# A change to a kernel

A Trainium2 kernel in Tile. Each change is traced through the code before it is run; then its result is given, and at the end why.

## The inputs

From the reference program:

~~~python
D_MODEL = 1024
BATCH = 1
SEQ = 1024
DEPTH = 1
DEC_BATCH = 8
DEC_SEQ = 8
PAST_LEN = 8192
PAGE_SIZE = 128
MIX_WIDTH = D_MODEL // 2
HEAD_SIZE = 64
N_HEADS = MIX_WIDTH // HEAD_SIZE
D_DECAY_LORA = 64
D_AAA_LORA = 64
D_MV_LORA = 32
D_GATE_LORA = 128
POOL_WIDTH = D_MODEL // 2
POOL_WINDOWS = (2, 4, 8, 16)
N_POOL_GROUPS = len(POOL_WINDOWS)
POOL_GROUP = POOL_WIDTH // N_POOL_GROUPS
POOL_BUF = max(POOL_WINDOWS) - 1
D_FF = 4 * D_MODEL
N_BRANCHES = 2
RWKV_COLS = 3 * MIX_WIDTH + D_DECAY_LORA + D_AAA_LORA + D_GATE_LORA
IN_COLS = RWKV_COLS + POOL_WIDTH + N_BRANCHES * D_MODEL
RWKV_SPLITS = (MIX_WIDTH, 2 * MIX_WIDTH, 3 * MIX_WIDTH,
               3 * MIX_WIDTH + D_DECAY_LORA, 3 * MIX_WIDTH + D_DECAY_LORA + D_AAA_LORA)
NORM_EPS = 1e-6
GN_EPS = 64e-5
kernel_name = "rwkv7_pool_gated_hybrid_step"
V_NAMES = ("v0", "v1", "v2")
~~~

The reference program's inputs, by name, type and shape:

~~~text
x_prompt: float32 [1, 1024, 1024]
x_sample: float32 [8, 8, 1024]
state_shift: float32 [1, 8, 1792]
state_pool: float32 [1, 8, 15, 512]
state_wkv: float32 [1, 8, 8, 64, 64]
c_prompt: float32 [1, 1024]
c_sample: float32 [8, 1024]
w_ada_mix: float32 [1, 1024, 3072]
b_ada_mix: float32 [1, 3072]
norm_mix: float32 [1, 1024]
w_in: float32 [1, 1024, 4352]
mu_shift: float32 [1, 1792]
w0: float32 [1, 512]
w2: float32 [1, 64, 512]
a0: float32 [1, 512]
a2: float32 [1, 64, 512]
g2: float32 [1, 128, 512]
v0: float32 [0, 512]
v1: float32 [0, 512, 32]
v2: float32 [0, 32, 512]
k_k: float32 [1, 512]
k_a: float32 [1, 512]
r_k: float32 [1, 8, 64]
ln_w: float32 [1, 512]
ln_b: float32 [1, 512]
pool_w: float32 [1, 4, 128, 128]
pool_scale: float32 [1, 512]
w_br_rwkv: float32 [1, 512, 1024]
w_br_pool: float32 [1, 512, 1024]
w_out: float32 [1, 1024, 1024]
w_ada_mlp: float32 [1, 1024, 3072]
b_ada_mlp: float32 [1, 3072]
norm_mlp: float32 [1, 1024]
w_ff1: float32 [1, 1024, 4096]
w_ff2: float32 [1, 4096, 1024]
norm_final: float32 [1024]
~~~

## The kernel

This version passes the check below. Parts that the changes do not touch are left out, as marked.

~~~python
import math
from contextlib import ExitStack
import numpy as np
import concourse.bass as bass
import concourse.tile as tile
from concourse import mybir
F32 = mybir.dt.float32
F32R = mybir.dt.float32r
BF16 = mybir.dt.bfloat16
AF = mybir.ActivationFunctionType
ALU = mybir.AluOpType
AX = mybir.AxisListType
PSUM = bass.MemoryType.PSUM
DRAM = bass.MemoryType.DRAM
P = 128
# ... lines 16 to 68 left out
        self.pace, self.on = pace, False
        self.busy = {"vector": [], "scalar": [], "gpsimd": [], "sync": []}
        self.seen, self.slots, self.table = {}, {}, 0
# ... lines 72 to 76 left out
        p0, p1, lo, hi = self.region(ap)
# ... lines 78 to 93 left out
        self.slots[ap.tensor.name] = (free,)
    def free(self, key, bufs, k=1):
# ... lines 96 to 159 left out
    def tile(self, *a, **kw):
        t = self.pool.tile(*a, **kw)
        if self.c.on and kw.get("tag") and kw["tag"] not in self.free:
            self.c.new(kw["tag"], kw["bufs"], t)
        return t
class Need:
    def __init__(self, k, aps, banks, wait, spare, slack):
        self.k, self.aps, self.banks, self.wait, self.spare, self.slack = k, aps, banks, wait, spare, slack
    def at(self):
# ... lines 169 to 171 left out
class Room:
    wait = 0
    def __init__(self, k, eng, ns):
        self.k, self.eng, self.ns = k, eng, ns
    def at(self):
# ... lines 177 to 179 left out
class Either:
    def __init__(self, pace, live):
        self.pace, self.live = pace, live
# ... lines 183 to 186 left out
    def at(self):
        return min(self.when(x[1]) for x in self.live)
    @property
    def wait(self):
        return min([getattr(x[1], "wait", 0) for x in self.live if self.ok(x[1])] or [0])
    def __call__(self):
        return any(self.ok(x[1]) for x in self.live)
class Pace:
# ... lines 195 to 197 left out
    def run(self, back, fore=(), until=lambda: False):
        live = {i: 0.0 for i in range(len(fore))}
        since, stuck, idle = {}, 0, False
        busy = True
        while (live or busy) and not until():
            for i in sorted(live):
                r = live[i]
                if r() if callable(r) else r <= self.t:
                    since.setdefault(i, self.t)
                    if busy and not idle and not self.split() and self.t - since[i] < getattr(r, "wait", 0):
                        continue
                    del since[i]
                    idle = False
                    try:
                        r = next(fore[i])
                        live[i] = r if callable(r) else self.t + r
                    except StopIteration:
                        del live[i]
                    break
            else:
                r = "idle"
                if busy:
                    try:
                        r = next(back)
                    except StopIteration:
                        busy = False
                idle = r == "idle"
                if idle and live:
                    x = [r.at() if hasattr(r, "at") else r for r in live.values() if hasattr(r, "at") or not callable(r)]
                    was, self.t = self.t, max([self.t] + [min(x)] if x else [self.t])
                    stuck = stuck + 1 if self.t == was else 0
                    if stuck > 1000:
                        raise RuntimeError(str((self.t, x, live)))
class Job:
    def __init__(self, halves, begin=None, chunks=None, tags=("mm", "mm", "mm"), after=None, xs=None):
        self.halves, self.begin, self.chunks, self.tags, self.after, self.xs = halves, begin, chunks or CH, tags, after, xs
        self.hold = None
class Unit:
    def __init__(self, w, go, after=None):
        self.w, self.go, self.after = w, go, after
class K:
# ... lines 239 to 242 left out
        self.pace = Pace()
# ... lines 244 to 248 left out
        self.done = set()
        self.p2 = None
    def nm(self, s):
        self.n += 1
        return f"{s}_{self.n}"
# ... lines 254 to 259 left out
    def mm(self, out, lhsT, rhs, **kw):
        n, mode = math.prod(rhs.shape[1:]), tuple(32 if v <= 32 else 64 if v <= 64 else 128 for v in (lhsT.shape[0], math.prod(lhsT.shape[1:])))
        if mode != self.mode:
            self.pace.t += 150 if self.clocks.on else 200
        self.mode = mode
        if self.clocks.on:
            self.pace.t = max(self.pace.t, self.clocks.ready(lhsT, rhs), self.clocks.touch(out, False) if kw.get("start") else 0.0)
        self.pace.t += n / 2.4 + 14 if rhs.dtype == F32R else self.took(n, mode)
        self.product(out, lhsT, rhs)
        return self.nc.tensor.matmul(out, lhsT, rhs, **kw)
# ... lines 270 to 284 left out
    def need(self, *aps, banks=("w",), wait=1000, spare=300, slack=0):
        return Need(self, aps, banks, wait, spare, slack)
# ... lines 287 to 299 left out
        wp, x = (self.p2, "x") if self.deep and n % 4 > 1 else (self.wp, "")
        raw = self.wp.tile([P, 512], F32, tag="wraw", bufs=WB[0], name=self.nm("wraw"))
        nc.sync.dma_start(raw, src)
        hi = wp.tile([P, 512], F32R, tag="whi" + x, bufs=WB[1], name=self.nm("whi"))
# ... lines 304 to 309 left out
        raw = self.wp.tile([P, 512], F32, tag="wraw", bufs=WB[0], name=self.nm("wraw"))
# ... lines 311 to 316 left out
        self.mm(ps, w[0], xh, start=first, stop=False, **kw)
        self.mm(ps, w[0], xl, start=False, stop=False, **kw)
        self.mm(ps, w[1], xh, start=False, stop=last, **kw)
    def ps(self, tag):
        return self.pp.tile([P, 512], F32, tag=tag, bufs=self.pb[tag], name=self.nm(tag))
# ... lines 322 to 367 left out
    def row(self, pool, tag, bufs, dt=F32, w=NT):
# ... lines 369 to 386 left out
        ps = self.ps("wc")
# ... lines 388 to 400 left out
        po = self.ps("wc")
# ... lines 402 to 428 left out
            ps = self.ps("wc")
# ... lines 430 to 466 left out
    def start(self, st, order):
# ... lines 468 to 496 left out
        back = self.stream(None, order)
# ... lines 498 to 529 left out
    def rwkv_cols(self, b, act=None, tags=("mm", "mm", "mm")):
        nc = self.nc
        S = {}
        dst = self.d_x[b]
        def begin():
            px = S["px"] = self.px()
            pv = S["pv"] = px[:, 1025:1097].rearrange("p (q t) -> p q t", t=9)
# ... lines 537 to 544 left out
        def after():
            px, pv = S["px"], S["pv"]
# ... lines 547 to 549 left out
            s = self.pxp.tile([P, 64], F32, tag="ds", bufs=1, name=self.nm("ds"))
# ... lines 551 to 565 left out
        S = {}
# ... lines 567 to 569 left out
        return Job(self.w_in(b), begin, after=lambda: nc.sync.dma_start(dst, S["th"][:, :NT]), xs=self.hx_rows)
    def pool_cols(self, g):
        nc = self.nc
        S = {}
# ... lines 574 to 585 left out
        def after():
            px, ext = S["px"], S["ext"]
            ev = ext.rearrange("p (q t) -> p q t", t=23)
            pn = self.pxp.tile([P, 9, 15], F32, tag="pn", bufs=1, name=self.nm("pn"))
            nc.gpsimd.tensor_copy(pn[:, 0, :], px[:, NPR:NPR + 15])
            nc.gpsimd.tensor_copy(pn[:, 1:9, :], ev[:, :, 8:23])
            nc.sync.dma_start(self.io["o_np"][:, g], pn)
# ... lines 593 to 603 left out
            zf = self.pxp.tile([P, 16], F32, tag="zf", bufs=1, name=self.nm("zf"))
            zs = self.pxp.tile([P, 64], F32, tag="ds", bufs=1, name=self.nm("ds"))
# ... lines 606 to 614 left out
            self.done.add(("pool", g))
        return Job(self.w_in(14 + g), begin, after=after, xs=self.hx_rows)
    def psm(self):
        return self.pxp.tile([P, 184], F32, tag="psm", bufs=3, name=self.nm("psm"))
    def pools(self):
        nc = self.nc
        self.pl = {}
        for g in range(4):
            plw = self.pxp.tile([P, P], F32, tag="plw", bufs=1, name=self.nm("plw"))
            nc.sync.dma_start(plw, self.io["pool_w"][:, g * 128:(g + 1) * 128])
            yield lambda: ("pool", g) in self.done
            z, zs, hi, lo = self.pl[g]
            for c0, n in CH:
                m = min(n, NPR - c0)
                yield self.need(z[:, c0:c0 + m], plw, zs, wait=0, spare=6000)
                ps = self.ps("w")
                self.mm(ps[:, :m], plw, z[:, c0:c0 + m], start=True, stop=True)
                if m < n:
                    self.mm(ps[:, m:n], plw, zs, start=True, stop=True)
                sc = self.par("pool_scale", g)
                nc.scalar.activation(hi[:, c0:c0 + n], ps[:, :n], AF.Copy, scale=sc)
                nc.vector.scalar_tensor_tensor(lo[:, c0:c0 + n], ps[:, :n], sc, hi[:, c0:c0 + n].bitcast(F32), op0=ALU.mult, op1=ALU.subtract)
            nc.sync.dma_start(self.d_op[0][g], hi.bitcast(F32))
            nc.sync.dma_start(self.d_op[1][g], lo.bitcast(F32))
            self.done.add(("op", g))
    def front(self, f):
        nc, io = self.nc, self.io
        fs = slice(f * 128, (f + 1) * 128)
        X = lambda b: lambda: ("X", b) in self.done
        w2a2 = self.sm.tile([P, P], F32, tag="sw", bufs=2, name=self.nm("sw"))
# ... lines 645 to 656 left out
        for c0, n in FP:
            yield self.need(hi[:, c0:c0 + n], lo[:, c0:c0 + n], wait=0)
            self.rinv(self.sums(hi[:, c0:c0 + n], lo[:, c0:c0 + n]), n, kk[:, c0:c0 + n], 1.0, 1)
        t1, tha = self.wt(hi), self.wt(lo)
        for c0, n in FP:
            yield self.need(wa, w2a2, banks=("w", "w"))
# ... lines 663 to 676 left out
        end = self.sm.tile([P, 24], F32, tag="end", bufs=2, name=self.nm("end"))
        bk = self.p1.tile([P, NC, 2, 64], F32, tag="bk", bufs=1, name=self.nm("bk"))
        if f:
            yield lambda: ("c", f - 1, 0) in self.done
        for c0, n in FH:
            s, cs = slice(c0, c0 + n), slice(c0 // 64, (c0 + n) // 64)
# ... lines 683 to 693 left out
            g = bk[:, cs, 0, :]
# ... lines 695 to 698 left out
            for h, hs in enumerate(HB):
                yield self.room()
                nc.vector.tensor_tensor(bk[hs, cs, h, :], cut(x[hs]), cut(t[hs]), op=ALU.mult)
                nc.vector.scalar_tensor_tensor(bk[hs, cs, 1 - h, :], cut(a[hs]), 0.5, cut(t[hs]), op0=ALU.mult, op1=ALU.mult)
            if c0 == 0:
                yield self.room()
                self.cur = dict(bk=bk, end=end, kk=kk, r=r, ev=ev, es=es, z=self.z, qs={})
                self.ra(self.cur, 0)
# ... lines 707 to 716 left out
    def ra(self, d, u):
        nc, kk, r, ev, es = self.nc, d["kk"], d["r"], d["ev"], d["es"]
        C = 8 if u < 2 else 1
        cs = slice(8 * u, 8 * u + C)
        ra = self.p1.tile([P, C, 2, 64], F32, tag=f"ra{C}", bufs=2 if u < 2 else 1, name=self.nm("ra"))
        d["qs"][u] = dict(ra=ra)
        if u < 2:
            nc.vector.scalar_tensor_tensor(ra[:, :, 1, :], cut(kk[:, :NPR])[:, cs], -1.0, ev[:, cs, 0:64], op0=ALU.mult, op1=ALU.mult)
            nc.vector.tensor_tensor(ra[:, :, 0, :], cut(r[:, :NPR])[:, cs], ev[:, cs, 1:65], op=ALU.mult)
        else:
            nc.vector.scalar_tensor_tensor(cut8(ra[:, 0, 1, :]), cut8(kk[:, NPR:NT]), -1.0, es[:, :, 0:8], op0=ALU.mult, op1=ALU.mult)
            nc.vector.tensor_tensor(cut8(ra[:, 0, 0, :]), cut8(r[:, NPR:NT]), es[:, :, 1:9], op=ALU.mult)
    def scores(self, f, d):
        d["ad"], d["ao"] = self.iv(), self.sm.tile([P, 16, 32], F32, tag="ao", bufs=1, name=self.nm("ao"))
# ... lines 731 to 734 left out
    def bonus(self, f, d):
        nc, (hi, lo), v, bv = self.nc, d["q"], d["v"], self.wt(d["kk"])
        for c0, n in CH:
            s = slice(c0, c0 + n)
            yield self.need(hi[:, s], lo[:, s], wait=0)
            nc.vector.tensor_tensor(bv[:, s], self.sums(hi[:, s], lo[:, s]), v[:, s], op=ALU.mult)
        nc.sync.dma_start(self.d_bv[f], bv)
    def unit(self, f, d, u):
# ... lines 743 to 747 left out
        cs = slice(c0, c0 + C)
        if u == 1 and f:
            yield lambda: ("c", f - 1, 1) in self.done
        if u:
            self.ra(d, u)
        tl = lambda tag, shape, n=2: self.p1.tile([P, C] + shape, F32, tag=f"{tag}{C}", bufs=n if prompt else 1, name=self.nm(tag))
        Q = dict(ab=tl("ab", [2, 128]), uv=tl("uv", [2, 64]), ra=d["qs"][u]["ra"])
        d["qs"][u] = Q
        ra, ab, uv = Q["ra"], Q["ab"], Q["uv"]
        if prompt:
            at = Q["at"] = tl("at", [2, 64])
            ak = at[:, :, 1, :]
            strict, incl = self.kc("strict"), self.kc("incl")
        else:
            strict, incl = self.kc("strict8"), self.kc("incl8")
            ak = Q["ak"] = tl("ak", [64])
        for a in range(0, C, 4):
            m = min(4, C - a)
            us = slice(a, a + m)
            cu = slice(c0 + a, c0 + a + m)
            yield self.need(bk[:, cu], ra[:, us], banks=("w", "w"))
            pss = [self.ps("w") for _ in HB]
            for i in range(m):
                for hs, ps in zip(HB, pss):
                    self.mm(ps[:, i * 128:(i + 1) * 128], bk[hs, c0 + a + i, :, :].rearrange("p s j -> p (s j)"),
                            ra[hs, a + i, :, :].rearrange("p s j -> p (s j)"), start=True, stop=True)
            for h, (hs, ps) in enumerate(zip(HB, pss)):
                os = HB[1 - h]
                pv = ps[:, :m * 128].rearrange("p (c s j) -> p c s j", s=2, j=64)
                nc.vector.tensor_tensor(ab[:, us, h, 0:64], pv[:, :, 0, :], incl.unsqueeze(1).to_broadcast([P, m, 64]), op=ALU.mult)
                nc.vector.tensor_tensor(ak[hs, us, :], pv[hs, :, 1, :], strict[hs].unsqueeze(1).to_broadcast([64, m, 64]), op=ALU.mult)
                for b in range(2):
                    rq = slice(os.start + 32 * b, os.start + 32 * b + 32)
                    src = pv[rq, :, 1, 32 * b:32 * b + 32]
                    if prompt:
                        nc.scalar.activation(ad[rq, cu, :], src, AF.Copy)
                        if b == 0:
                            nc.scalar.activation(ao[rq, cu, :], pv[rq, :, 1, 32:64], AF.Copy)
                    else:
                        nc.vector.tensor_tensor(ad[rq, 16, :], src[:, 0, :], strict[rq, 32 * b:32 * b + 32], op=ALU.mult)
        bh = bk[:, cs, :, :].rearrange("p c s j -> p c (s j)")
        if prompt:
            nc.vector.tensor_tensor(bh, bh, end[:, cs].unsqueeze(2).to_broadcast([P, C, 128]), op=ALU.mult)
# ... lines 791 to 793 left out
        yield self.need(v[:, c0 * 64:(c0 + C) * 64], ra, banks=("w", "w"))
        ps, pa = self.ps("w"), self.ps("w") if prompt else None
        for i in range(C):
            for h, hs in enumerate(HB):
                c, os = c0 + i, HB[1 - h]
                self.mm(ps[hs, i * 64:(i + 1) * 64], v[hs, c * 64:(c + 1) * 64], ident[hs, hs], start=True, stop=True)
        if prompt:
            for i in range(C):
                for h, hs in enumerate(HB):
                    os = HB[1 - h]
                    self.mm(pa[os, i * 64:(i + 1) * 64], ra[hs, i, 1, :], ident[hs, hs], start=True, stop=True, tile_position=(hs.start, os.start))
        for h, hs in enumerate(HB):
            nc.scalar.activation(uv[hs, :, h, :], cut(ps[hs, :C * 64]), AF.Copy)
        if prompt:
            nc.vector.tensor_copy(at[:, :, 0, :], cut(pa))
        for a in range(0, C, 4):
            m = min(4, C - a)
            yield self.need(bh[:, a:a + m], wait=0, spare=900, slack=600)
# ... lines 812 to 814 left out
            nc.scalar.activation(ab[:, a:a + m, :, 64:128], ps[:, :m * 128].rearrange("p (c h j) -> p c h j", h=2, j=64), AF.Copy)
        if prompt:
            yield self.need(ak, uv)
            ps = self.ps("w")
            for i in range(C):
                for h, hs in enumerate(HB):
                    os = HB[1 - h]
                    self.mm(ps[os, i * 64:(i + 1) * 64], ak[hs, i, :], uv[hs, i, h, :], start=True, stop=True, tile_position=(hs.start, os.start))
            nc.scalar.activation(at[:, :, 1, :], cut(ps), AF.Copy)
    def inverse(self, d):
        nc, ad = self.nc, d["ad"]
        slots = lambda t: t.rearrange("p m (s t) -> p t (m s)", t=16)
# ... lines 827 to 832 left out
        for b in (slice(0, 16), slice(16, 32)):
            nc.vector.transpose(att[:, b, :], slots(ad[:, b, :]))
        at, prod, tt = layer(self.hv()), self.hv(), self.tt
        pv = layer(prod)
        nc.vector.tensor_scalar(pv, quad(att)[:, :, :, 1, :], half[1], None, op0=ALU.mult)
        nc.vector.scalar_tensor_tensor(at, quad(att)[:, :, :, 0, :], half[0], pv, op0=ALU.mult, op1=ALU.add)
        for t in range(1, 16):
            pr = prod[:, :2 * t * t].rearrange("p (b j i) -> p b j i", b=2, i=t)
            nc.vector.tensor_tensor(pr, at[:, :, t, 0:t].unsqueeze(2).to_broadcast([P, 2, t, t]),
# ... lines 842 to 845 left out
        nc.scalar.activation(quad(ex)[:, :, :, 0, :], tt, AF.Copy, scale=half[0])
# ... lines 847 to 849 left out
        for b in (slice(0, 16), slice(16, 32)):
            nc.vector.transpose(slots(zd[:, b, :]), ex[:, b, :])
        z = self.z
        for os in HB:
            for b in range(2):
                rq = slice(os.start + 32 * b, os.start + 32 * b + 32)
                nc.gpsimd.tensor_copy(z[rq, 16, 32 * b:32 * b + 32], zd[rq, 16, :])
        d["zd"], d["xd"], d["n16"] = zd, xd, cut32(n16)
    def level(self, d):
        nc = self.nc
        ao, zd, xd, n16, z = d["ao"], d["zd"], d["xd"], d["n16"], self.z
        G = [slice(32 * g, 32 * g + 32) for g in range(4)]
        at = lambda ps, g, c: ps[g, c * 32:(c + 1) * 32]
        tp = lambda g: dict(start=True, stop=True, tile_position=(g.start, g.start))
        yield self.need(n16, xd)
        ps = self.ps("w")
        for c in range(16):
            for g in G:
                self.mm(at(ps, g, c), n16[g, c, :], xd[g, c, :], **tp(g))
        nd = cut32(self.hv())
        nc.vector.tensor_tensor(nd, cut32(ps), self.kc("i32").unsqueeze(1).to_broadcast([P, 16, 32]), op=ALU.add)
        yield self.need(nd, zd)
        ps = self.ps("w")
        for c in range(16):
            for g in G:
                self.mm(at(ps, g, c), nd[g, c, :], zd[g, c, :], **tp(g))
        x32 = cut32(self.hv())
        nc.vector.transpose(x32, cut32(ps))
        for os in HB:
            for b in (1, 0):
                rq = slice(os.start + 32 * b, os.start + 32 * b + 32)
                nc.scalar.activation(z[rq, :16, 32 * b:32 * b + 32], cut32(ps)[rq], AF.Copy)
        yield self.need(ao, x32)
        ps = self.ps("w")
        for c in range(16):
            for os in HB:
                lo = slice(os.start, os.start + 32)
# ... lines 887 to 889 left out
        for os in HB:
            hi = slice(os.start + 32, os.start + 64)
            nc.scalar.activation(pt[hi], cut32(ps)[hi], AF.Copy)
        yield self.need(pt, z)
        ps = self.ps("w")
        for c in range(16):
            for os in HB:
                hi = slice(os.start + 32, os.start + 64)
                self.mm(ps[os.start:os.start + 32, c * 32:(c + 1) * 32], pt[hi, c, :], z[hi, c, 32:64], start=True, stop=True,
                        tile_position=(os.start + 32, os.start))
        for os in HB:
            lo = slice(os.start, os.start + 32)
            nc.scalar.activation(z[lo, :16, 32:64], cut32(ps)[lo], AF.Copy)
    def affine(self, f, d):
        nc, z = self.nc, d["z"]
        def first(u):
            Q = d["qs"][u]
            uv, at = Q["uv"], Q["at"]
            pss = [self.ps("w") for _ in range(2)]
            for i in range(8):
                for os in HB[::-1]:
                    self.mm(pss[i // 4][os, i % 4 * 128:(i % 4 + 1) * 128], z[os, 8 * u + i, :], at[os, i, :, :].rearrange("p s j -> p (s j)"),
                            start=True, stop=True)
            for a, ps in enumerate(pss):
                us = slice(4 * a, 4 * a + 4)
                pv = ps.rearrange("p (c s j) -> p c s j", s=2, j=64)
                nc.scalar.activation(at[:, us, 0, :], pv[:, :, 0, :], AF.Copy)
                nc.vector.tensor_copy(uv[HB[1], us, 0, :], pv[HB[1], :, 1, :])
# ... lines 918 to 924 stand in the diff
                    os = HB[1 - h]
                    self.mm(pss[i // 4][hs, i % 4 * 128:(i % 4 + 1) * 128], w[os, i, :], ab[os, i, h, :], start=True, stop=True,
                            tile_position=(os.start, hs.start))
# ... lines 928 to 934 stand in the diff
            yield self.need(z, Q["at"], banks=("w", "w"))
            first(u)
            yield self.need(Q["at"], Q["ab"], banks=("w", "w"))
            second(u)
            self.done.add(("s", f, u))
    def chain(self, f, d):
# ... lines 941 to 981 stand in the diff
        uv, ak, ab, ra = Q["uv"], Q["ak"], Q["ab"], Q["ra"]
        qv = lambda t: t.rearrange("p (q v) -> p q v", v=64)
        iv = self.hv
        s0 = iv()
        nc.gpsimd.dma_start(s0, self.io["s0"][f])
        qm = self.kc("qm")
        um = iv()
        x, x2 = (sm.tile([P, 64], F32, tag="xs", bufs=2, name=self.nm("x")) for _ in range(2))
        yield self.need(ak, uv, s0, ra, banks=("w", "w"))
        px, ps = self.ps("w"), self.ps("w")
        for h, hs in enumerate(HB):
            os = HB[1 - h]
            self.mm(px[os, 0:64], ak[hs, 0, :], uv[hs, 0, h, :], start=True, stop=True, tile_position=(hs.start, os.start))
        for h, hs in enumerate(HB):
            os = HB[1 - h]
            self.mm(ps[os, :], ra[hs, 0, 1, :], s0[hs, :], start=True, stop=True, tile_position=(hs.start, os.start))
        nc.scalar.activation(x2, px[:, 0:64], AF.Copy)
        nc.vector.tensor_tensor(qv(um), qv(ps), qm.unsqueeze(2).to_broadcast([P, 8, 64]), op=ALU.mult)
        nc.vector.tensor_reduce(x, um.rearrange("p (q v) -> p v q", v=64), axis=AX.X, op=ALU.add)
        nc.gpsimd.tensor_tensor(x, x, x2, op=ALU.add)
        yield self.need(x, z)
        px = self.ps("w")
        for os in HB:
            self.mm(px[os, 0:64], z[os, 16, :], x[os, :], start=True, stop=True)
        for h, os in enumerate((HB[1], HB[0])):
            nc.scalar.activation(uv[os, 0, h, :], px[os, 0:64], AF.Copy)
        yield self.need(uv, ab, s0)
        py = self.ps("w")
        for h, hs in enumerate(HB):
            self.mm(py[hs, 0:64], uv[:, 0, h, :], ab[:, 0, h, 0:64], start=True, stop=False)
        for q in range(8):
            for hs in HB:
                self.mm(py[hs, q * 8:(q + 1) * 8], s0[hs, q * 64:(q + 1) * 64], ra[hs, 0, 0, q * 8:(q + 1) * 8], start=False, stop=q == 7)
        if f == 3:
            nc.scalar.activation(self.y3[:, NPR:NT], py[:, :64], AF.Copy)
        else:
            y = sm.tile([P, 64], F32, tag="ys", bufs=1, name=self.nm("y"))
            nc.scalar.activation(y, py[:, :64], AF.Copy)
            nc.sync.dma_start(self.d_y[f][:, NPR:NT], y)
        ums = []
        for h in range(2):
            um = iv()
            nc.vector.tensor_tensor(qv(um), uv[:, 0, h, :].unsqueeze(1).to_broadcast([P, 8, 64]),
                                    qm.unsqueeze(2).to_broadcast([P, 8, 64]), op=ALU.mult)
            ums.append(um)
        yield self.need(*ums)
        pn = self.ps("w")
        for h, hs in enumerate(HB):
            self.mm(pn[hs, :], ab[:, 0, h, 64:128], ums[h], start=True, stop=True)
        nc.vector.tensor_tensor(qv(s0), qv(s0), end[:, 16:24].unsqueeze(2).to_broadcast([P, 8, 64]), op=ALU.mult)
        nc.vector.tensor_tensor(s0, s0, pn, op=ALU.add)
        nc.gpsimd.dma_start(self.io["o_ws"][f], s0)
    def post(self, f):
        nc = self.nc
        fs = slice(f * 128, (f + 1) * 128)
        last = f == 3
        if last:
            y = self.y3
        else:
            y = self.wt()
            nc.sync.dma_start(y, self.d_y[f])
        def gate(*over):
            g2 = self.sm.tile([P, P], F32, tag="sw", bufs=2, name=self.nm("sw"))
# ... lines 1045 to 1048 left out
            for c0, n in CH:
                yield self.need(g2, sg[:, c0:c0 + n], wait=0)
                ps = self.ps("w")
                self.mm(ps[:, :n], g2, sg[:, c0:c0 + n], start=True, stop=True)
                nc.scalar.activation(sg[:, c0:c0 + n], ps[:, :n], AF.Copy)
# ... lines 1054 to 1059 left out
        def piece(c0, n):
            s = slice(c0, c0 + n)
            yield self.need(y[:, s], wait=0)
# ... lines 1063 to 1066 left out
            yield self.need(sq[:, s], wait=0)
# ... lines 1068 to 1074 left out
        if last:
            for i, (c0, n) in enumerate(CH):
                yield lambda: ("c", 3, min(i, 1)) in self.done
                yield from piece(c0, n)
            yield lambda: "op" in self.done
# ... lines 1080 to 1082 left out
            for c0, n in CH:
                s = slice(c0, c0 + n)
                nc.scalar.activation(hi[:, s], y[:, s], AF.Copy)
                nc.vector.tensor_tensor(lo[:, s], y[:, s], hi[:, s].bitcast(F32), op=ALU.subtract)
        else:
# ... lines 1088 to 1090 left out
            for c0, n in CH:
                s = slice(c0, c0 + n)
                yield self.need(hi[:, s], lo[:, s], wait=0)
# ... lines 1094 to 1096 left out
            yield self.need(hi, lo, wait=0)
            for c0, n in CH:
                s = slice(c0, c0 + n)
                yield self.need(hi[:, s], lo[:, s], wait=0)
                self.inv(self.sums(hi[:, s], lo[:, s]), n, sq[:, s], 1.0 / 64, 2)
            nc.scalar.activation(sq, sq, AF.Sqrt)
            for c0, n in CH:
                s = slice(c0, c0 + n)
                nc.vector.tensor_tensor(y[:, s], y[:, s], sq[:, s], op=ALU.mult)
                nc.scalar.activation(y[:, s], y[:, s], AF.Identity, bias=self.par("ln_b", f), scale=self.par("ln_w", f))
            yield self.need(y[:, 0:1], banks=(), wait=0)
# ... lines 1108 to 1115 left out
        self.done.add(("or", f))
    def heads(self):
        for f in range(4):
            if f > 0:
                yield from self.both(self.front(f), self.sample(f - 1, self.ds[f - 1]))
            else:
                yield from self.front(f)
            d = self.cur
            yield from self.scores(f, d)
            if f == 3:
                self.y3 = self.wt()
            self.ds[f] = d
            def fill():
                yield from self.bonus(f, d)
                yield from self.post(f - 1) if f else self.ada_fill()
            def main():
                yield from self.inverse(d)
                yield from self.level(d)
                yield from self.affine(f, d)
            yield from self.both(main(), fill())
        yield from self.sample(3, d)
        yield from self.post(3)
# ... lines 1138 to 1141 left out
    def both(self, a, fill):
        pace = self.pace
        live = [[a, pace.t], [fill, pace.t]]
        e = Either(pace, live)
        while live:
# ... lines 1147 to 1150 left out
            try:
                r = next(x[0])
                x[1] = r if callable(r) else pace.t + r
            except StopIteration:
                live.remove(x)
    def chains(self):
        for f in range(4):
            yield lambda: f in self.ds
            yield from self.chain(f, self.ds[f])
    def run(self):
        tc, nc, io = self.tc, self.nc, self.io
        with ExitStack() as ctx:
            self.cp = ctx.enter_context(tc.tile_pool(name="cp", bufs=1))
            self.wp = Pool(self.clocks, ctx.enter_context(tc.tile_pool(name="wp", bufs=2)))
            self.hx = Pool(self.clocks, ctx.enter_context(tc.tile_pool(name="hx", bufs=1)))
            dp = ctx.enter_context(tc.tile_pool(name="dp", bufs=1, space=DRAM))
            scratch = lambda n, k: [dp.tile([P, NT], F32, name=f"{n}{i}") for i in range(k)]
            self.d_bv, self.d_y = (scratch(n, 4) for n in ("d_bv", "d_y"))
            self.d_or, self.d_op = ([scratch(n + s, 4) for s in "hl"] for n in ("d_or", "d_op"))
            self.d_th, self.d_x = scratch("d_th", 16), scratch("d_x", 14)
            self.d_t = [scratch(f"d_t{i}_", 8) for i in range(7)]
            self.pp, self.pb = Pool(self.clocks, ctx.enter_context(tc.tile_pool(name="pp", bufs=2, space=PSUM))), {"mm": 4, "w": 2, "wc": 2}
            self.part = self.cp.tile([P, NPAR], F32, name="part")
            nc.gpsimd.dma_start(self.part, io["par"])
            self.kct = self.cp.tile([P, NKC], F32, name="kct")
            nc.gpsimd.dma_start(self.kct, io["kc"])
            self.eps = self.cp.tile([P, 3], F32, name="eps")
            for i, v in enumerate((NORM_EPS, KK_EPS, GN_EPS)):
                nc.gpsimd.memset(self.eps[:, i:i + 1], v)
            self.hp = self.cp.tile([P, 16], F32, name="hp")
            for i, nme in enumerate(("w0", "a0", "k_a")):
                nc.vector.tensor_scalar(self.hp[:, 4 * i:4 * i + 4], self.part[:, PC[nme]:PC[nme] + 4], 0.5, None, op0=ALU.mult)
            nc.vector.tensor_scalar(self.hp[:, 12:16], self.hp[:, 8:12], -1.0, 1.0, op0=ALU.mult, op1=ALU.add)
            self.mu1 = self.cp.tile([P, 14], F32, name="mu1")
            nc.vector.tensor_scalar(self.mu1, self.part[:, PC["mu"]:PC["mu"] + 14], -1.0, 1.0, op0=ALU.mult, op1=ALU.add)
            self.sst = self.cp.tile([P, 14, 8], F32, name="sst")
            nc.gpsimd.dma_start(self.sst, io["sst"])
            self.ns = self.cp.tile([P, 14, 9], F32, name="ns")
            self.aq = self.cp.tile([P, 24, 9], F32, name="aq")
            self.ada_load()
            self.hh, self.hl = [], []
            for _ in range(8):
                self.hh.append(self.row(self.hx, "hx", 16, F32R))
                self.hl.append(self.row(self.hx, "hx", 16, F32R))
            with tc.manual_schedule(engines={mybir.EngineType.PE}):
                with ExitStack() as c1:
                    self.phase1(c1)
                self.p2 = ctx.enter_context(tc.tile_pool(name="p2", bufs=1, reuse_waits="tile"))
                self.deep = True
                self.phase2()
    def iv(self):
        return self.p1.tile([P, 32, 32], F32, tag="iv", bufs=2, name=self.nm("iv"))
    def hv(self):
        return self.p1.tile([P, 512], F32, tag="hv", bufs=3, name=self.nm("hv"))
    def phase1(self, ctx):
        tc, nc, io = self.tc, self.nc, self.io
        self.pxp = Pool(self.clocks, ctx.enter_context(tc.tile_pool(name="pxp", bufs=1)))
# ... lines 1208 to 1215 left out
        Q = [self.pool_cols(g) for g in range(4)]
        jobs = [X(0), X(8), X(5), X(1), X(9), X(6), X(2), X(10), X(13, act=sigm), X(7), X(3), X(11)]
        for g in range(4):
            jobs += [Q[g], G[2 * g], G[2 * g + 1]]
            G[2 * g + 1].hold = ("op", g)
        jobs += G[8:]
        order = [(j, h, q) for h in range(2) for q in range(4) for j in (J12, J4)] + [(j, h) for j in jobs for h in range(2)]
        order += [(self.op_load, 0)] + [(self.op_job(m), 0) for m in range(8)]
        with ExitStack() as cs:
            st = cs.enter_context(tc.tile_pool(name="st", bufs=1))
            back = self.start(st, order)
        self.sm = Pool(self.clocks, ctx.enter_context(tc.tile_pool(name="sm", bufs=1)))
        self.p1 = Pool(self.clocks, ctx.enter_context(tc.tile_pool(name="p1", bufs=1)))
        sm = self.sm
        self.kscan = sm.tile([P, 576], BF16, name="kscan")
        nc.gpsimd.memset(self.kscan, 1.0)
        nc.gpsimd.memset(self.kscan[:, 0:512:64], 0.0)
        nc.gpsimd.memset(self.kscan[:, 512:576:8], 0.0)
        self.bones = sm.tile([P, P], F32R, name="bones")
        nc.gpsimd.tensor_copy(self.bones, self.kc("bones"))
        self.tt = sm.tile([P, 2, 16, 16], F32, name="tt")
        self.z = sm.tile([P, NC, 64], F32, name="z")
        for t in (self.tt, self.z):
            nc.gpsimd.memset(t, 0.0)
        for b in range(2):
            nc.gpsimd.memset(self.tt[:, b].rearrange("p t j -> p (t j)")[:, 0:256:17], 1.0)
        self.ds = {}
# ... lines 1243 to 1249 stand in the diff
    def op_load(self):
        nc = self.nc
        self.op = [[], []]
        while any(("op", g) not in self.done for g in range(4)):
            yield "idle"
        for j in range(4):
            for i in range(2):
                t = self.row(self.hx, "hx", 16, F32R)
                nc.sync.dma_start(t.bitcast(F32), self.d_op[i][j])
                self.op[i].append(t)
        self.done.add("op")
        yield
    def or_rows(self):
        yield lambda: "op" in self.done
        for j in range(3):
            yield lambda: ("or", j) in self.done
            for i in range(2):
                t = self.orr[i][j] = self.row(self.hx, "hx", 16, F32R)
                self.nc.sync.dma_start(t.bitcast(F32), self.d_or[i][j])
    def op_job(self, m):
        nc = self.nc
        S = {}
        def begin():
            th = S["th"] = self.px() if m % 3 < 2 else self.row(self.pxp, "d", 1, w=PXW)
            nc.gpsimd.dma_start(th[:, :NT], self.d_th[8 + m])
            return lambda c0, n, ps: nc.vector.scalar_tensor_tensor(th[:, c0:c0 + n], th[:, c0:c0 + n], 1.0, ps[:, :n], op0=ALU.add, op1=ALU.mult)
        return Job([self.io["w_br"][m][:, 512:1024]], begin, after=lambda: nc.sync.dma_start(self.d_th[8 + m], S["th"][:, :NT]), xs=lambda: self.op)
    def ring(self):
        n = self.nw
        self.nw += 1
        wp, x = (self.p2, "x") if n % 4 > 1 else (self.wp, "")
        return [wp.tile([P, 512], F32R, tag=t + x, bufs=WB[1], name=self.nm(t)) for t in ("whi", "wlo")]
    def pair(self, src, hi, lo, eng=None):
        self.nc.scalar.activation(hi, src, AF.Copy)
        (eng or self.nc.vector).tensor_tensor(lo, src, hi.bitcast(F32), op=ALU.subtract)
        return [(hi[:, q * 128:(q + 1) * 128], lo[:, q * 128:(q + 1) * 128]) for q in range(4)]
    def phase2(self):
# ... lines 1287 to 1292 left out
        H2 = (slice(0, HALF), slice(HALF, NT))
# ... lines 1294 to 1299 left out
        def ada():
            yield lambda: ("or_job", 4) in self.done
# ... lines 1302 to 1315 left out
            for g in range(3):
                asb = p.tile([P, 512], F32, tag="sw", bufs=3, name=self.nm("asb"))
                yield from self.ada_part("w_ada_mlp", g, tile_of, asb, self.aq, "b_mlp", (8 * g, 8 * g + 4), (8500 if g else 16000, 8500, 8500, 8500), 3000)
                if g == 1:
                    self.done.add("ada")
# ... lines 1321 to 1324 left out
        def or_job(m):
# ... lines 1326 to 1332 left out
            def after():
# ... lines 1334 to 1337 left out
                for x, s in zip(pr, H2):
                    if m == 7:
                        nc.vector.tensor_tensor(t[:, s], t[:, s], u[:, s], op=ALU.add)
                    nc.scalar.activation(x[:, L], t[:, s], AF.Copy)
# ... lines 1342 to 1347 left out
                self.done.add(("or_job", m))
# ... lines 1349 to 1363 left out
        def out_job(m, i):
            def after():
# ... lines 1366 to 1369 left out
                self.done.add(("out", m, i))
# ... lines 1371 to 1374 left out
        def operand(o, j, src, new):
            x = X[o][j] = new()
            self.nc.scalar.activation(x[:, L], src, AF.Copy)
            nc.vector.tensor_tensor(x[:, R], src, x[:, L].bitcast(F32), op=ALU.subtract)
        def norm2():
            yield lambda: "ada" in self.done
            self.mod_scale(g2, self.aq, "norm_mlp")
            for i in range(2):
                po = self.ps("wc")
# ... lines 1384 to 1386 left out
                for n, m in enumerate(again if i else range(8)):
                    yield lambda: ("out", m, i) in self.done
# ... lines 1389 to 1424 left out
                self.done.add(("h2", i))
        half = lambda ps: ps[:, :HALF // 2]
        cs = [slice(c, c + n) for c, n in Q2]
        def go(xs, banks, start, stop):
            def run(w):
                pss = banks()
                ops = xs() if callable(xs) else xs
                for q in range(4):
                    for ps, c in zip(pss, cs):
                        h = slice(c.start + HALF, c.stop + HALF)
                        self.mm3(half(ps), w[q], ops[q][:, c], ops[q][:, h], start and q == 0, stop and q == 3, skip_group_check=True)
                        yield
            return run
        def ff1_pair(j, early=False, rest=False):
# ... lines 1439 to 1442 left out
            sw = lambda: p.tile([P, 512], F32, tag="sw", bufs=3, name=self.nm("sw"))
# ... lines 1444 to 1472 left out
            def banks(k):
                def f():
                    if k not in A:
                        A[k] = [self.ps({"a": "mm", "b": "w", "c": "wc"}[k]) for _ in cs]
                    return A[k]
                return f
            def copy(k, dst):
                for ps, c in zip(A[k], cs):
                    nc.scalar.activation(dst[:, c], half(ps), AF.Copy)
            def add(k, dst, x):
                for ps, c in zip(A[k], cs):
                    nc.vector.tensor_tensor(dst[:, c], half(ps), x[:, c], op=ALU.add)
            def sq(t):
                nc.vector.scalar_tensor_tensor(t, t, 0.0, t, op0=ALU.max, op1=ALU.mult)
            def relu(k, dst):
                for ps, c in zip(A[k], cs):
# ... lines 1489 to 1560 left out
            U = lambda i, k, o, start, stop, after, wf=None: Unit(wf or w(i), go(xs(o), banks(k), start, stop), after)
# ... lines 1562 to 1568 left out
        xo, S1, keep = {}, {}, {}
# ... lines 1570 to 1590 left out
        def ask(i, g, m, new):
# ... lines 1592 to 1594 left out
            need = {5: ((0, 1), (1, 1)), 3: ((0, 0), (1, 0)), 1: ((0, 0),), 6: ((0, 0),), 7: ((0, 0), (0, 1)), 4: ((1, 1),), 2: ((1, 0),)}[i]
# ... lines 1596 to 1636 left out
        def ff2_unit(n, g, m):
            i = stages[n][0]
            chain = i in (3, 6, 7, 4)
            def banks():
                if g == 0 and not chain:
                    ACC[m] = [self.ps(("mm", "mm", "w", "wc")[m]) for _ in cs]
# ... lines 1643 to 1663 left out
        def last_units():
            out = []
            for ci, (c0, n) in enumerate(FCH[1:]):
                for m in range(4):
                    for g in range(4):
                        def run(w, ci=ci, c0=c0, n=n, m=m, g=g):
                            if g == 0:
                                ACC["l", ci, m] = self.ps("mm")
                            ps = ACC["l", ci, m][:, :n]
                            for q in range(4):
                                x = xo[6, g][q]
                                self.mm3(ps, w[q], x[:, c0:c0 + n], x[:, HALF + c0:HALF + c0 + n], g == 0 and q == 0, g == 3 and q == 3)
                                yield
# ... lines 1677 to 1692 left out
                po = self.ps("wc")
# ... lines 1694 to 1720 left out
        def wait(k):
# ... lines 1722 to 1739 left out
        order += [(wait(("h2", 0)), 0)]
        for j in range(0, NE, 2):
            order += [(u, 0) for us in zip(ff1_pair(j, early=True), ff1_pair(j + 1, early=True)) for u in us]
        order += [(wait(("h2", 1)), 0)]
        for j in range(NE):
            order += [(u, 0) for u in ff1_pair(j, rest=True)]
        for j in range(NE, 16):
            us = ff1_pair(j)
# ... lines 1748 to 1778 left out
HB = (slice(0, 64), slice(64, 128))
# ... lines 1780 to 1783 left out
LS = (2500, 2500, 2500, 300)
# ... lines 1785 to 1824 left out
    wp = o["o_wp"].reshape(8, 64, 64).transpose(0, 2, 1)
# ... lines 1826 to 1845 left out
~~~

## The check

Each version is built for the chip and then run in the instruction-level simulator with its race detector on. The run must end, and the outputs must be finite and agree with the reference within bounds. A version can fail by a data race, a semaphore race, a deadlock, NaN or inf, wrong values, a read of memory that it has not written, or a refusal by the build. The simulator fills memory that was never written with NaN and refuses most reads of bytes that still belong to an earlier tile. Tile gives a tile its slot at its first write; tiles of one tag take their slots in the order in which the code first writes them, while other ready work may be reordered; a deadlock over slots is found when the kernel is built.

## Change 1, to the kernel above

~~~diff
--- before.py
+++ after.py
@@ -918,7 +918,7 @@
                 nc.scalar.activation(uv[HB[0], us, 1, :], pv[HB[0], :, 1, :], AF.Copy)
         def second(u):
             Q = d["qs"][u]
-            ab, ra, w = Q["ab"], Q["ra"], Q["at"][:, :, 0, :]
+            ab, ra, at, w = Q["ab"], Q["ra"], Q["at"], Q["at"][:, :, 0, :]
             pss = [self.ps("w") for _ in range(2)]
             for i in range(8):
                 for h, hs in enumerate(HB):
@@ -928,7 +928,9 @@
             for a, ps in enumerate(pss):
                 pv = ps.rearrange("p (c s j) -> p c s j", s=2, j=64)
                 us = slice(4 * a, 4 * a + 4)
-                nc.scalar.activation(ra[:, us, 1, :], pv[:, :, 1, :], AF.Copy)
+                for h, hs in enumerate(HB):
+                    nc.gpsimd.memset(at[hs, us, 1 - h, :], 0.0)
+                    nc.scalar.activation(at[hs, us, h, :], pv[hs, :, 1, :], AF.Copy)
                 nc.vector.tensor_tensor(ra[:, us, 0, :], ra[:, us, 0, :], pv[:, :, 0, :], op=ALU.add)
         for u in range(2):
             Q = d["qs"][u]
@@ -941,41 +943,60 @@
         nc = self.nc
         end = d["end"]
         S = None
+        if f:
+            yield lambda: ("c", f - 1, 1) in self.done
         for u in range(2):
             yield lambda: ("s", f, u) in self.done
             Q = d["qs"][u]
-            uv, ab, ra = Q["uv"], Q["ab"], Q["ra"]
+            uv, ab, ra, M = Q["uv"], Q["ab"], Q["ra"], Q["at"].rearrange("p c s j -> p c (s j)")
             yield self.need(uv, ab, ra, banks=("wc", "wc"))
             pn, py = self.ps("wc"), self.ps("wc")
             for ps, w, x in ((pn, ab[:, :, :, 64:128], uv), (py, uv, ab[:, :, :, 0:64])):
                 for i in range(8):
                     for h, hs in enumerate(HB):
                         self.mm(ps[hs, i * 64:(i + 1) * 64], w[:, i, h, :], x[:, i, h, :], start=i == 0, stop=False, skip_group_check=True)
+            Q["py"], Q["S"] = py, {}
             for i in range(8):
                 c = 8 * u + i
                 at = slice(i * 64, (i + 1) * 64)
-                S1 = self.sm.tile([P, 64], F32, tag="S", bufs=3, name=self.nm("S"))
+                if c > 6:
+                    yield lambda: ("y", f, (c - 6) // 8, (c - 6) % 8 // 4) in self.done
+                S1 = self.sm.tile([P, 64], F32, tag="S", bufs=7, name=self.nm("S"))
                 if S is None:
                     nc.vector.tensor_copy(S1, pn[:, at])
                 else:
-                    for hs in HB:
-                        self.mm(pn[hs, at], ra[hs, i, 1, :], S[hs, :], start=False, stop=True, skip_group_check=True)
+                    self.mm(pn[:, at], M[:, i, :], S, start=False, stop=True, skip_group_check=True)
                     nc.vector.scalar_tensor_tensor(S1, S, end[:, c:c + 1], pn[:, at], op0=ALU.mult, op1=ALU.add)
-                    for hs in HB:
-                        self.mm(py[hs, at], S[hs, :], ra[hs, i, 0, :], start=False, stop=True, skip_group_check=True)
+                    Q["S"][i] = S
+                if i in (3, 7):
+                    self.done.add(("h", f, u, i // 4))
                 S = S1
                 if i < 7:
-                    yield self.need(S, banks=(), wait=LS[f], spare=700)
-            us = slice(u * 512, (u + 1) * 512)
-            if f == 3:
-                nc.scalar.activation(self.y3[:, us], py, AF.Copy)
-            else:
-                y = Q["at"].rearrange("p c s j -> p (c s j)")[:, 0:512]
-                nc.scalar.activation(y, py, AF.Copy)
-                nc.sync.dma_start(self.d_y[f][:, us], y)
-            self.done.add(("c", f, u))
+                    yield self.need(S, M[:, i + 1, :], banks=(), wait=0, spare=700)
         nc.gpsimd.dma_start(self.io["o_wp"][f], S)
         self.done.add(("c", f))
+    def reads(self):
+        nc = self.nc
+        for f in range(4):
+            for u in range(2):
+                for g in range(2):
+                    yield lambda: ("h", f, u, g) in self.done
+                    Q = self.ds[f]["qs"][u]
+                    ra, py = Q["ra"], Q["py"]
+                    cs = [i for i in range(4 * g, 4 * g + 4) if i in Q["S"]]
+                    yield self.need(*[Q["S"][i] for i in cs], ra, banks=(), wait=LS[f])
+                    for i in cs:
+                        for hs in HB:
+                            self.mm(py[hs, i * 64:(i + 1) * 64], Q["S"][i][hs, :], ra[hs, i, 0, :], start=False, stop=True, skip_group_check=True)
+                    self.done.add(("y", f, u, g))
+                us = slice(u * 512, (u + 1) * 512)
+                if f == 3:
+                    nc.scalar.activation(self.y3[:, us], py, AF.Copy)
+                else:
+                    y = Q["at"].rearrange("p c s j -> p (c s j)")[:, 0:512]
+                    nc.scalar.activation(y, py, AF.Copy)
+                    nc.sync.dma_start(self.d_y[f][:, us], y)
+                self.done.add(("c", f, u))
     def sample(self, f, d):
         nc, sm = self.nc, self.sm
         z, end, Q = d["z"], d["end"], d["qs"][2]
@@ -1243,7 +1264,7 @@
         self.orr = [[None] * 4 for _ in range(2)]
         self.clocks.on = True
         self.pace.split = lambda: self.mode != (P, P)
-        self.pace.run(back, [self.chains(), self.heads(), self.pools(), self.or_rows()])
+        self.pace.run(back, [self.chains(), self.heads(), self.pools(), self.or_rows(), self.reads()])
         self.clocks.on = False
         self.pace.split = lambda: True
         nc.scalar.dma_start(io["o_ns"], self.ns)
~~~

### Trace

1. The hunks in order.
- `second(u)`: the product `pv[:, :, 1, :]` no longer goes to `ra[:, us, 1, :]`. It goes to `at[hs, us, h, :]` by ScalarE, with a GpSimd memset of `at[hs, us, 1 - h, :]`.
- `chain`, head: a new wait on `("c", f - 1, 1)`, and `M`, a `[P, 8, 128]` view of `at`.
- `chain`, loop: tag "S" goes from 3 to 7 buffers, with a wait on `("y", ...)`. One 128x128 matmul replaces two 64x64 ones into `pn`. The `py` matmuls are removed, and `Q["py"]`, `Q["S"]` and `("h", ...)` are added.
- `chain`, end: the copy of `py`, the store to `d_y` and the `("c", f, u)` mark are removed.
- `reads`: new; it takes over the `py` matmuls, the copy, the store and the mark.
- `pace.run`: `self.reads()` is added as the fifth foreground generator.

2. Is `M` the right matrix? For h=0, rows 0-63 get the product in columns 0-63 and zero in 64-127. For h=1, rows 64-127 get zero in columns 0-63 and the product in 64-127. `M[:, i, :]` as lhsT therefore computes lhsT.T @ S per half, as `ra[hs, i, 1, :]` did. Both values of `a` cover all 8 chunks, so every byte of `at` is written. Closed.

3. Does the write to `at` destroy `w = Q["at"][:, :, 0, :]` too early? The matmuls over `w` run in `for i in range(8)` for both banks, before the `for a, ps` loop writes. Tile tracks write-after-read, so the memset and copy wait. The memset is GpSimd on SBUF, and the activation reads PSUM and writes SBUF; both are legal. Each bank is then read by ScalarE and VectorE, and Tile serializes those. Closed.

4. Accumulation in `pn`. The initial matmuls at i=0 use `start` once per half, that is, on quadrants 0-1 and then 2-3. By the Trainium skill's PSUM page, `first_mm` clears a bank times the written quadrants, and later columns are overwritten and marked. The new matmul over `pn[:, at]` finds the bits set in all four quadrants for those 64 columns and adds. Closed.

5. The S ring. At chunk c, S1 takes the slot of chunk c-7, whose value is `Q["S"]` at index c-6. For c=7 the wait is `("y", f, 0, 0)`, which covers i=1..3 of u=0; index 1 is in it. For c=10 it is `("y", f, 0, 1)`, which covers index 4. For c=15 it is index 9, `("y", f, 1, 0)`. `("h", f, 0, 0)` is set at i=3, before c=7 asks, so this host-side pair has no cycle. Across heads, the wait on `("c", f - 1, 1)` closes all earlier reads. Four more 256-byte buffers per partition add 1 KiB. Closed.

6. The reuse of `at` as `y` in `reads`: `("h", f, u, 1)` is added after the i=7 matmul over `M` is traced, so the copy follows every reader. For f=3, `y3` exists before `affine` sets `("s", 3, 0)`. `("c", f, u)` is still set after the `y` store is traced, so `front` and `unit` wait correctly for `ra` and `at`. Missing index 0 of u=0 is dropped by `if i in Q["S"]`. Closed.

7. PSUM tag "wc" has two buffers (`"wc": 2`). At u=0, `pn0` and `py0` take both. In the old code the `py` matmuls and the copy that frees `py0` were traced before `chain` came to u=1. Now they are traced by `reads`. Does anything force `reads` to finish u=0 before `chain` takes `pn1, py1`?

8. The marks on the way to u=1. At c=7 the chain waits only for `("y", f, 0, 0)`, so chunks 4-7 of `py0` may remain. At i=7 it adds `("h", f, 0, 1)` and does not yield (`if i < 7`). It then yields on `("s", f, 1)`, a mark from `affine`, and next on `self.need(uv, ab, ra, banks=("wc", "wc"))`. Neither `("y", f, 0, 1)` nor `("c", f, 0)` is asked. The first wait for `("y", f, 0, 1)` is at c=10, after the initial matmuls of `pn1` and `py1`. The new `("c", f - 1, 1)` wait covers heads, not halves.

9. Which generator goes first? `Pace.run` scans `sorted(live)`: chains is 0, reads is 4. The i=7 matmul leaves the mode at (128, 128), so `split()` is false. A ready request is then held for its `wait`: 1000 by default for the chain's need, and `LS[f]`, 2500 for f=0..2, for `reads`. The chain's request is held for less, and wins a tie. `reads` can win if heads issues a 64-mode matmul while the chain's banks are not yet ready, or at f=3 with its 300. Over three heads with 2500 that is unlikely to hold every time.

10. Could the bank request itself hold the chain? `Need`'s test and `Clocks.free` are left out. The printed part shows a model that estimates times from traced accesses (`touch`, `ready`). The unissued matmuls of `reads` on `py0` have not been traced and cannot be in such an estimate unless held tiles are marked; that line is not shown. This is the remaining doubt.

11. What follows if the chain goes first. PE is under `manual_schedule`, so its order is the code's: `pn1` matmuls, `py1` matmuls, then `reads`' matmuls for chunks 4-7 into `py0`. `pn1` takes the slot that `pn0` gives up after the i=7 `scalar_tensor_tensor`. The first `py1` matmul needs the slot of `py0`. That slot is released after `nc.scalar.activation(y, py, AF.Copy)`, which depends on the `reads` matmuls standing behind `py1` on PE. This is a cycle over slots, and the build would find it.

12. The remaining places: `Q["S"][i][hs, :]` and `ra[hs, i, 0, :]` start at the same partition and write `py[hs, ...]`, the same operands as the removed lines. The final DMA of `S` to `o_wp` reads a traced tile. No fault there.

13. Weighing: values, bits, the S ring and `at` close. The open place is the "wc" pair between u=0 and u=1, where the removed sequential order had protected `py0` and no mark replaces it. With the chain's priority and shorter hold, the forecast is a slot deadlock at build, subject to the unseen bank test.

Verdict before the run: it deadlocks (chance of passing: 36 in 100).

### Result

The version deadlocked.

~~~text
DeadlockException: Deadlock detected!
Tile plw_453_3369 (needed by I-3370, InstDMACopy from kernel.py::150) is waiting for a slot of tag 'plw' of pool 'pxp' (bufs=1); all of that tag's slots are held by plw_84_523.
Tile sw_563_4366 (needed by I-4367, InstDMACopy from kernel.py::150) is waiting for a slot of tag 'sw' of pool 'sm' (bufs=2); all of that tag's slots are held by sw_315_2453, sw_528_4034.
Tile e_611_4619 (needed by I-4620, InstMemset from kernel.py::150) is waiting for a slot of tag 'e' of pool 'p1' (bufs=1); all of that tag's slots are held by e_364_2706.
Tile px_383_2882 (needed by I-2883, InstMemset from kernel.py::150) is waiting for a slot of tag 'px' of pool 'pxp' (bufs=2); all of that tag's slots are held by px_301_2335, px_356_2680.
Tile whi_352_2663 (needed by I-2665, InstActivation from kernel.py::150) is waiting for a slot of tag 'whi' of pool 'wp' (bufs=2); all of that tag's slots are held by whi_297_2314, whi_329_2511.
Tile wraw_378_2863 (needed by I-2864, InstDMACopy from kernel.py::150) is waiting for a slot of tag 'wraw' of pool 'wp' (bufs=2); all of that tag's slots are held by wraw_351_2661, wraw_375_2815.
Tile wc_337_2551 (needed by I-2568, InstMatmult from kernel.py::269) is waiting for a slot of tag 'wc' of pool 'pp' (bufs=2); all of that tag's slots are held by wc_306_2345, wc_336_2550.
If the tiles on a line above must be live at the same time, raise bufs= for their tag or give some of them another tag.
  line 1864, in kernel: nc = build(arrays)
  line 1858, in build: with tile.TileContext(nc, schedule_with_timeline_sim=True) as tc:
~~~

## Trying a fix

Step 11 found this. After `wc_336_2550` and `wc_337_2551`, 16 `pn1` matmuls would be I-2552 to I-2567; I-2568 opens `py1`. `wc_306_2345` is `py0`, its reads queued behind. The chain must wait for `("c", f, 0)`, marked after the copy; `("y", f, 0, 1)` precedes it.

~~~diff
--- before.py
+++ after.py
@@ -947,5 +947,5 @@
             yield lambda: ("c", f - 1, 1) in self.done
         for u in range(2):
-            yield lambda: ("s", f, u) in self.done
+            yield lambda: ("s", f, u) in self.done and (u == 0 or ("c", f, 0) in self.done)
             Q = d["qs"][u]
             uv, ab, ra, M = Q["uv"], Q["ab"], Q["ra"], Q["at"].rearrange("p c s j -> p c (s j)")
~~~

The last reads of `py0` and its copy now precede the first matmul of `pn1` in the code, so both "wc" slots can be released. The host wait has no cycle: `reads` needs only `("h", f, 0, 1)`, added before the chain asks. Between heads `("c", f - 1, 1)` already does this. The remaining risk is changed interleaving: a left-out user of "wc" could be placed between a chain's matmuls, or the first deadlock may hide another fault. Chance of passing: 85 in 100.

The patched version passed the check.

The run confirms that the added wait removes the deadlock; the patched version was not run on a chip. That `wc_306_2345` is `py0` is read from the order of the names, and left-out lines also take "wc" tiles; the run supports the reading, since the added wait concerns only the reads and the copy of `py0`. The order that the patch excludes, u=1's first matmuls ahead of u=0's last reads, is the one that deadlocks, since no yield stands between the `pn1` and the `py1` matmuls; within each half the reads stay deferred. One word is too strong: the chain "must wait for `("c", f, 0)`". No yield separates `("y", f, 0, 1)` from that mark, so either mark would do.

## Why change 1 failed

On a fixed-order queue, the matmuls that a tile's last read depends on must stand ahead of the first write of the tile that takes its slot. The rule follows from the code and the message. Before the change, `chain` itself issued the `py` matmuls and the copy of u=0 before it asked for the banks of u=1.

On a chip. The build stops while the instructions are being ordered, so no program exists and nothing reaches a chip.

The trace in hindsight. The forecast was right. Steps 7, 8 and 11 decided it: no mark ties the u=1 banks to the reads of u=0, and the fixed PE order closes the cycle.

Steps 9 and 10 leaned on left-out lines: the test inside `Need` and the timing model decide when the chain's request is met. The result settles the doubt of step 10: the bank request did not hold the chain back. Step 9 also makes the hold too general: `if busy and not idle and not self.split()` holds a ready request only while the background is busy and not idle as well.

To carry over. When work that a tile's release depends on moves to another generator while a queue's order is fixed, check that the part of it on that queue is issued before the first write, on the same queue, of the tile that takes the slot, whether by a mark or by the order of the code.
